# A change to a kernel

A Trainium2 kernel in Tile for eight cores. Each change is traced through the code before it is run; then its result is given, and at the end why.

## The inputs

From the reference program:

~~~python
D_MODEL = 1024
BATCH = 1
SEQ = 1024
DEPTH = 2
HEAD_DIM = 64
A_Q_HEADS = 8
A_KV_HEADS = 2
A_GROUP = A_Q_HEADS // A_KV_HEADS
WINDOW = 128
BLOCK = 128
B_HEADS = 8
A_WIDTH = A_Q_HEADS * HEAD_DIM
A_KV_WIDTH = A_KV_HEADS * HEAD_DIM
B_WIDTH = B_HEADS * HEAD_DIM
ATTN_WIDTH = A_WIDTH + B_WIDTH
ATTN_SPLITS = (A_WIDTH, A_KV_WIDTH, A_KV_WIDTH, B_WIDTH, B_WIDTH, B_WIDTH, B_HEADS, ATTN_WIDTH)
ATTN_IN = sum(ATTN_SPLITS)
REL_BUCKETS = 32
REL_MAX_EXACT = 16
REL_MAX_DIST = 128
LRU_WIDTH = D_MODEL
LRU_BLOCKS = 8
LRU_BLOCK_W = LRU_WIDTH // LRU_BLOCKS
CONV_WIDTH = 4
LRU_C = 8.0
N_ATTN_LAYERS = (DEPTH + 1) // 2
N_LRU_LAYERS = DEPTH // 2
EPS = 1e-6
kernel_name = "hybrid_swa_fox_rglru_adaln"
_drawn_inputs = setup_float32
def setup_float32(seed: int = 0) -> dict:
    key = jax.random.key(0)
    ks = jax.random.split(key, 22)
    nrm = lambda k, shape, s: jax.random.normal(k, shape, jnp.float32) * s
    a0 = jax.random.uniform(ks[19], (N_LRU_LAYERS, LRU_WIDTH), jnp.float32, 0.9, 0.999) ** (1.0 / LRU_C)
    return {
        "x": nrm(ks[0], (BATCH, SEQ, D_MODEL), 1.0),
        "c": nrm(ks[1], (BATCH, D_MODEL), 1.0),
        "rel_bias": nrm(ks[2], (REL_BUCKETS, A_Q_HEADS), 0.2),
        "norm_g": 1.0 + nrm(ks[3], (DEPTH, D_MODEL), 0.05),
        "ada_w": nrm(ks[4], (DEPTH, D_MODEL, 3 * D_MODEL), 0.3 * D_MODEL ** -0.5),
        "ada_b": nrm(ks[5], (DEPTH, 3 * D_MODEL), 0.02),
        "attn_w_in": nrm(ks[6], (N_ATTN_LAYERS, D_MODEL, ATTN_IN), D_MODEL ** -0.5),
        "attn_sinks": nrm(ks[7], (N_ATTN_LAYERS, A_Q_HEADS), 0.5),
        "attn_b_f": jax.random.uniform(ks[8], (N_ATTN_LAYERS, B_HEADS), jnp.float32, 1.0, 4.0),
        "attn_w_out": nrm(ks[9], (N_ATTN_LAYERS, ATTN_WIDTH, D_MODEL), ATTN_WIDTH ** -0.5),
        "lru_w_in": nrm(ks[10], (N_LRU_LAYERS, D_MODEL, 2 * LRU_WIDTH), D_MODEL ** -0.5),
        "lru_conv_w": nrm(ks[11], (N_LRU_LAYERS, CONV_WIDTH, LRU_WIDTH), CONV_WIDTH ** -0.5),
        "lru_conv_b": nrm(ks[12], (N_LRU_LAYERS, LRU_WIDTH), 0.02),
        "lru_w_a": nrm(ks[13], (N_LRU_LAYERS, LRU_BLOCKS, LRU_BLOCK_W, LRU_BLOCK_W), LRU_BLOCK_W ** -0.5),
        "lru_b_a": nrm(ks[14], (N_LRU_LAYERS, LRU_WIDTH), 0.02),
        "lru_w_x": nrm(ks[15], (N_LRU_LAYERS, LRU_BLOCKS, LRU_BLOCK_W, LRU_BLOCK_W), LRU_BLOCK_W ** -0.5),
        "lru_b_x": nrm(ks[16], (N_LRU_LAYERS, LRU_WIDTH), 0.02),
        "lru_lambda": jnp.log(a0) - jnp.log1p(-a0),
        "lru_w_out": nrm(ks[17], (N_LRU_LAYERS, LRU_WIDTH, D_MODEL), LRU_WIDTH ** -0.5),
        "final_g": 1.0 + nrm(ks[18], (D_MODEL,), 0.05),
    }
def setup_float32(seed=0):
    import zlib
    import numpy as np
    out = dict(_drawn_inputs(seed))
    spreads = {}
    factors = {'rel_bias': 8.0,
     'norm_g': 7.075,
     'ada_b': 2.854,
     'attn_sinks': 200.0,
     'attn_b_f': 3.761,
     'lru_conv_b': 4.899,
     'lru_b_a': 42.905,
     'lru_b_x': 36.412}
    for name, (base, spread) in spreads.items():
        noise = np.random.default_rng([zlib.crc32(name.encode()), seed]).standard_normal(out[name].shape)
        drawn = base * np.exp(spread * noise) if base else spread * noise
        out[name] = __import__('jax').numpy.asarray(drawn.astype(out[name].dtype))
    for name, factor in factors.items():
        out[name] = (out[name] * factor).astype(out[name].dtype)
    return out
def setup_inputs():
    return {k: jnp.asarray(v).astype(jnp.bfloat16) for k, v in setup_float32(0).items()}
~~~

## The kernel

This version passes the check below. Parts that the changes do not touch are left out, as marked.

~~~python
import math
import ml_dtypes
import numpy as np
import concourse.bass as bass
from concourse import mybir
from concourse.replica_groups import PhysicalAddress, get_dma_mask_from_physical, logical_to_physical_core_id
BF = mybir.dt.bfloat16
HF = mybir.dt.float16
F32 = mybir.dt.float32
AF = mybir.ActivationFunctionType
OP = mybir.AluOpType
AX = mybir.AxisListType
MESH = ("core_a", "core_b", "hbm")
RG = [list(range(8))]
NEG = -1e30
EPS = 1e-6
T1 = 131
def input_shard_spec():
    return {
        "x": (None, MESH, None),
        "rel_bias": (None, MESH),
        "ada_w": (None, None, MESH),
        "ada_b": (None, MESH),
        "attn_sinks": (None, MESH),
        "attn_b_f": (None, MESH),
    }
def _buckets():
    rel = np.arange(128)
    nf = np.maximum(rel, 1).astype(np.float32)
    large = 16 + (
        np.log(nf / np.float32(16)) / np.float32(math.log(128 / 16)) * np.float32(16)
    ).astype(np.int32)
    large = np.minimum(large, 31)
    return np.where(rel < 16, rel, large)
def _tables():
    bf = ml_dtypes.bfloat16
    ident = np.eye(128, dtype=np.float32)
# ... lines 38 to 50 left out
    per = np.zeros((8, 128, 10), np.float32)
# ... lines 52 to 59 left out
def kernel(tc, ins, outs):
    nc = tc.nc
    out = outs[0]
    V, S, G, T = nc.vector, nc.scalar, nc.gpsimd, nc.tensor
# ... lines 64 to 69 left out
    with (
        tc.sbuf_pool(name="sb", bufs=1) as P,
        tc.tile_pool(name="dr", bufs=1, space=bass.MemoryType.DRAM) as DR,
# ... lines 73 to 75 left out
    ):
        def sb(shape, dt, name, tag=None):
            return P.tile(shape, dt, name=name, tag=tag or name)
        def b2(shape, name, dt=F32):
            return PS.tile(shape, dt, name=name, tag="b2", bufs=2)
        def b1(shape, name, dt=F32):
            return PS.tile(shape, dt, name=name, tag="b1", bufs=4)
        epsb = sb([128, 1], F32, "epsb")
        V.memset(epsb[:], EPS)
        xs = sb([128, 1024], BF, "xs")
# ... lines 86 to 88 left out
        cc_ = sb([128, 8], BF, "cc")
        nc.scalar.dma_start(out=cc_[:], in_=ins["c"][0].rearrange("(p k) -> p k", p=128))
        ident, cm, cmt, trib = (pk[:, i * 128 : i * 128 + 128] for i in range(4))
# ... lines 92 to 98 left out
        W = sb([128, 8, 513], BF, "W")
        w_in = ins["attn_w_in"][0]
        kvh = pid // 4
        def wseg(eng, dst0, src0, n=64):
            eng.dma_start(
                out=W[:, :, dst0 : dst0 + n],
                in_=w_in[:, bass.ds(src0, n)].rearrange("(k p) c -> p k c", p=128),
            )
# ... lines 107 to 112 left out
        skb = sb([128, 1], BF, "skb")
        per = sb([128, 10], F32, "per")
        brow = sb([8, 2, 128], BF, "brow")
        blk = sb([8, 1024], BF, "blk")
# ... lines 117 to 133 left out
        def late_loads2():
            wseg(nc.sync, 385, pid * 64 + 2312)
            wseg(nc.sync, 449, pid * 64 + 2824)
        def late_loads3():
            nc.sync.dma_start(out=per[:], in_=t_per[bass.ds(pid, 1), :, :].rearrange("a p c -> (a p) c"))
            for i, nm in enumerate(("lru_b_a", "lru_b_x")):
                nc.sync.dma_start(out=brow[:, i, :], in_=ins[nm][0].rearrange("(g p) -> g p", p=128))
            nc.sync.dma_start(out=blk[:], in_=t_blk[:, :])
        ones_t = sb([128, 128], BF, "ones_t")
        G.memset(ones_t[:], 1.0)
        ones = ones_t[:]
        onesf_t = sb([128, 128], F32, "onesf_t")
        G.memset(onesf_t[:], 1.0)
        ones_f = onesf_t[:]
        qB = sb([128, 1024], HF, "qB")
        kB = sb([128, 1024], HF, "kB")
        qA = sb([128, 1024], HF, "qA")
        kA = sb([128, 1024], HF, "kA")
# ... lines 152 to 161 left out
        G.memset(vA[:], 2.0)
        yT = sb([128, 8, T1], HF, "yT")
        G.memset(yT[:, 0, 0:3], 0.0)
        id16 = sb([128, 128], HF, "id16")
        ident16 = id16[:]
        junk = sb([128, 1024], BF, "junk")
        junk2 = sb([128, 512], BF, "junk2")
        ss0 = sb([128, 2], F32, "ss0")
        S.activation(junk[:, 0:512], xs[:, 0:512], AF.Square, accum_out=ss0[:, 0:1])
        V.scalar_tensor_tensor(junk2[:], xs[:, 512:1024], 1.0, xs[:, 512:1024], OP.mult, OP.mult, accum_out=ss0[:, 1:2])
        csg = sb([128, 8], F32, "csg")
        V.tensor_scalar(csg[:], cc_[:], -80.0, None, OP.max)
        V.tensor_copy(id16[:], ident)
        S.activation(csg[:], csg[:], AF.Exp, scale=-1.0)
        rs0 = sb([128, 1], F32, "rs0")
        V.tensor_add(rs0[:], ss0[:, 0:1], ss0[:, 1:2])
        S.activation(rs0[:], rs0[:], AF.Ln, bias=epsb[:], scale=1.0 / 1024)
        S.activation(rs0[:], rs0[:], AF.Exp, scale=-0.5)
        V.tensor_scalar(csg[:], csg[:], 1.0, None, OP.add)
        V.reciprocal(csg[:], csg[:])
        cact = sb([128, 8], HF, "cact")
        V.tensor_mul(cact[:], csg[:], cc_[:])
        xn = sb([128, 1024], HF, "xn")
        V.tensor_scalar(xn[:, 0:512], xs[:, 0:512], rs0[:], None, OP.mult)
        V.tensor_scalar(xn[:, 512:1024], xs[:, 512:1024], rs0[:], None, OP.mult)
        pxn = b1([128, 8, 128], "pxn", HF)
        for k in range(8):
            T.transpose(pxn[:, k, :], xn[:, k * 128 : k * 128 + 128], ident16)
        xnT = [sb([128, 4, 128], HF, f"xnT{i}") for i in range(2)]
        V.tensor_copy(xnT[0][:], pxn[:, 0:4, :])
        S.copy(xnT[1][:], pxn[:, 4:8, :])
        def modulation(l, eng=None):
            pm = b1([128, 3], f"pm{l}")
            for n in range(3):
                for k in range(8):
                    T.matmul(pm[:, n : n + 1], ada[l][:, k, n * 128 : n * 128 + 128], cact[:, k : k + 1],
                             start=(k == 0), stop=False)
                T.matmul(pm[:, n : n + 1], adab[0:1, l * 384 + n * 128 : l * 384 + n * 128 + 128],
                         ones[0:1, 0:1], start=False, stop=True)
            ml = sb([128, 3], F32, f"ml{l}")
            if eng is None:
                V.tensor_copy(ml[:], pm[:])
            else:
                eng.copy(ml[:], pm[:])
            mg = sb([128, 8, 3], F32, f"mg{l}")
            return ml, mg
        ml0, mg0 = modulation(0)
        nc.sync.dma_start(out=gatef[:], in_=ml0[:, 0:1])
# ... lines 210 to 212 left out
        hxg = sb([128, 8, 24], BF, "hxg")
        with tc.collective(replica_groups=RG, shared_outs=[hr[0][:], hr[1][:], mg0[:]], sems=3) as cc:
            inc = cc.remote_dma_broadcast_einops(
                hr[0][:], xnT[0][:], remote_sem=cc.sems[0], repeat="R p k f -> S p R k f")
# ... lines 217 to 235 left out
        vecT = sb([128, 72], F32, "vecT")
        V.tensor_copy(vecT[:, 0:16], pvec[:])
        pwm = b2([128, 512], "pwm")
        for _ in range(6):
            T.matmul(pwm[:], ident, xs[:, 0:512], start=True, stop=True)
        mods = [mg0[:].rearrange("p r f -> p (r f)"), None]
# ... lines 242 to 250 left out
        def load_wo(h):
            nc.sync.dma_start(out=wo[h * 64 : h * 64 + 64, :, :],
                              in_=wov[h * 512 : h * 512 + 512, :].rearrange("(r p) c -> p r c", p=64))
        def load_win(k, half):
            nc.sync.dma_start(out=win[:, k : k + 4, half * 1024 : half * 1024 + 1024],
                              in_=ins["lru_w_in"][0, k * 128 : k * 128 + 512, half * 1024 : half * 1024 + 1024].rearrange(
                                  "(k p) c -> p k c", p=128))
# ... lines 258 to 265 left out
        KO = (0, 2, 3, 1, 4, 6, 7, 5)
        pq = [b1([128, 512], f"pq{h}") for h in range(2)]
        def proj(dst, c0, ks):
            for k in ks:
                for h in range(2):
                    T.matmul(dst[h][:], W[:, k, c0 : c0 + 128], hT[:, k, h * 512 : h * 512 + 512],
                             start=(k == KO[0]), stop=(k == KO[7]))
# ... lines 273 to 279 left out
        for g0, gn in ((0, 6), (6, 2)):
# ... lines 281 to 286 left out
            for b in range((gn + 2) // 3):
                m = min(3, gn - b * 3)
                n0 = g0 + b * 3
                pvv = pv[:, b, 0 : m * 129].rearrange("p (m c) -> p m c", c=129)
                V.tensor_scalar(z[:, n0 : n0 + m], pvv[:, :, 128], bfb[:], None, OP.add)
                V.tensor_copy(vB[:, n0 : n0 + m, 0:64], pvv[:, :, 0:64])
                V.tensor_copy(vA[:, n0 : n0 + m, 0:64], pvv[:, :, 64:128])
        eb = sb([128, 768], BF, "eb")
        for i in range(2):
            pe_ = b1([128, 384], f"pe{i}")
            T.matmul(pe_[:], rbs[:].to_broadcast([33, 128]), oh[:, i * 384 : i * 384 + 384], start=True, stop=True)
            S.copy(eb[:, i * 384 : i * 384 + 384], pe_[:])
        ed = [DR.tile([128, 384], BF, name=f"ed{i}", tag=f"ed{i}") for i in range(2)]
# ... lines 300 to 313 left out
        tbn, tbt = tb
        pvec2 = b1([128, 72], "pvec2", BF)
        T.transpose(pvec2[:], vec[:], ident[0:72, 0:72])
        V.tensor_copy(vecT[:, 16:72], pvec2[:, 16:72])
        lam = vecT[:, 16:24]
        sp = sb([128, 8], F32, "sp")
        sp2 = sb([128, 8], F32, "sp2")
        diagw = sb([128, 32, 128], BF, "diagw")
        cwb = sb([128, 32], BF, "cwb")
        cp = sb([128, 8], F32, "cp")
        cws = sb([128, 8], F32, "cws")
        lf = sb([128, 8], F32, "lf")
        S.activation(lf[:], z[:], AF.Abs)
        S.activation(lf[:], lf[:], AF.Exp, scale=-1.0)
        S.activation(lf[:], lf[:], AF.Ln, bias=1.0)
        S.activation(sp[:], lam, AF.Abs)
        S.activation(sp[:], sp[:], AF.Exp, scale=-1.0)
        S.activation(sp[:], sp[:], AF.Ln, bias=1.0)
        S.preload_act_table_set("exp_and_others")
        G.tensor_copy(cwb[:], vecT[:, 24:56])
        G.tensor_tensor(diagw[:], ident.unsqueeze(1).to_broadcast([128, 32, 128]),
                        cwb[:].unsqueeze(2).to_broadcast([128, 32, 128]), OP.mult)
        nlf = sb([128, 8], F32, "nlf")
        V.tensor_scalar(z[:], z[:], 0.0, None, OP.min)
        V.tensor_sub(nlf[:], lf[:], z[:])
        exc = sb([128, 8], F32, "exc")
        V.memset(exc[:, 0:1], 0.0)
        V.tensor_tensor_scan(exc[:, 1:8], nlf[:, 0:7], nlf[:, 0:7], 0.0, OP.add, OP.bypass)
        pkk = [b1([128, 512], f"pkk{h}") for h in range(2)]
        proj(pkk, 128, KO[0:4])
        pF = b1([128, 8], "pF")
        T.matmul(pF[:], tri, nlf[:], start=True, stop=False)
        T.matmul(pF[:], ones_f, exc[:], start=False, stop=True)
        nF = sb([128, 8], F32, "nF")
        V.tensor_scalar(nF[:], pF[:], 1.0 / 64, None, OP.mult)
        aug = sb([128, 8, 3], HF, "aug")
        for i in range(3):
# ... lines 351 to 354 left out
        for h in range(2):
            pa = b1([128, 512], f"pa{h}")
            for i in range(4):
                T.matmul(pa[64:67, i * 128 : i * 128 + 128], aug[:, h * 4 + i, :], ident16, start=True, stop=True)
            if h == 0:
                V.tensor_copy(kB[64:67, 0:512], pa[64:67, :])
            else:
                S.copy(kB[64:67, 512:1024], pa[64:67, :])
        proj(pkk, 128, KO[7:8])
        for h in range(2):
            hs_ = slice(h * 512, h * 512 + 512)
            hr_ = slice(512 - h * 512, 1024 - h * 512)
            S.copy(kA[64:128, hs_], pkk[h][64:128, :])
            V.tensor_copy(kB[0:64, hr_], pkk[1 - h][0:64, :])
        def halo():
            hxm = sb([128, 24, 8], F32, "hxm")
            V.tensor_tensor(hxm[:], hxg[:].rearrange("p r c -> p c r"),
                            per[:, 0:8].unsqueeze(1).to_broadcast([128, 24, 8]), OP.mult)
            hxs = sb([128, 24], F32, "hxs")
            V.tensor_reduce(hxs[:], hxm[:], AX.X, OP.add)
            V.tensor_copy(xT[:, :, 0:3], hxs[:].rearrange("p (k t) -> p k t", t=3))
            V.tensor_scalar(sp2[:], lam, 0.0, -1.0, OP.min, OP.mult)
            V.tensor_add(sp[:], sp[:], sp2[:])
            V.tensor_scalar(cp[:], sp[:], -4.0, None, OP.mult)
            V.tensor_reduce(cws[:], vecT[:, 24:56].rearrange("p (j k) -> p k j", j=4), AX.X, OP.add)
        def late_consts():
            V.scalar_tensor_tensor(gs[1][:], mods[1][:, 8:16], 1.0, vecT[:, 8:16], OP.add, OP.mult)
        mr = sb([128, 8], F32, "mr")
        mA = sb([128, 8], HF, "mA")
        mB = sb([128, 8], HF, "mB")
        skf = sb([128, 1], F32, "skf")
        V.tensor_copy(skf[:], skb[:])
        es = sb([128, 8], F32, "es")
        def max_row(m_t, hf, dst, row, eng):
            pm_ = b1([128, 512], f"pmx{row}_{hf}")
            for i in range(4):
                T.matmul(pm_[row : row + 1, i * 128 : i * 128 + 128], m_t[:, hf * 4 + i : hf * 4 + i + 1], ident16,
                         start=True, stop=True)
            if eng is S:
                S.copy(dst[row : row + 1, hf * 512 : hf * 512 + 512], pm_[row : row + 1, :])
            else:
                V.tensor_copy(dst[row : row + 1, hf * 512 : hf * 512 + 512], pm_[row : row + 1, :])
        def nat_a(hf):
            sA = b2([128, 4, 256], f"sA{hf}")
            for i in range(4):
                n = hf * 4 + i
                if n == 0:
                    T.matmul(sA[:, 0, 0:128], ident, tbn[:, 0:1].to_broadcast([128, 128]), start=True, stop=True)
                    T.matmul(sA[:, 0, 128:256], qA[:, 0:128], kA[:, 0:128], start=True, stop=False)
                    T.matmul(sA[:, 0, 128:256], ident, tbn[:, 128:256], start=False, stop=True)
                else:
                    T.matmul(sA[:, i, :], qA[:, n * 128 : n * 128 + 128],
                             kA[:, n * 128 - 128 : n * 128 + 128], start=True, stop=False)
                    T.matmul(sA[:, i, :], ident, tbn[:], start=False, stop=True)
            hs_ = slice(hf * 4, hf * 4 + 4)
            V.tensor_reduce(mr[:, hs_], sA[:], AX.X, OP.max)
            V.tensor_scalar(mA[:, hs_], mr[:, hs_], skf[:], 1.0 / 64, OP.max, OP.mult)
        mrB = sb([128, 8], F32, "mrB")
        def nat_b(n):
            w = n * 128 + 128
            sB = b1([128, 512], f"sB{n}") if n < 4 else b2([128, 1024], f"sB{n}")
            for c0 in range(0, w, 512):
                c1 = min(w, c0 + 512)
                last = c1 == w
                T.matmul(sB[:, c0:c1], qB[:, n * 128 : n * 128 + 128], kB[:, c0:c1], start=True, stop=not last)
                if last:
                    T.matmul(sB[:, w - 128 : w], ident, cm, start=False, stop=True)
            V.tensor_reduce(mrB[:, n : n + 1], sB[:, 0:w], AX.X, OP.max)
# ... lines 423 to 438 left out
        def pv_a(hf):
            oA = b1([128, 4, 65], f"oA{hf}")
            for i in range(4):
                n = hf * 4 + i
                if n > 0:
                    T.matmul(oA[:, i, :], pA[:, n - 1, 128:256], vA[:, n - 1, :], start=True, stop=False)
                T.matmul(oA[:, i, :], pA[:, n, 0:128], vA[:, n, :], start=(n == 0), stop=True)
            dd = den[:, hf * 4 : hf * 4 + 4]
            V.scalar_tensor_tensor(dd, es[:, hf * 4 : hf * 4 + 4], 2.0, oA[:, :, 64], OP.mult, OP.add)
            V.reciprocal(dd, dd)
            V.tensor_tensor(y[:, hf * 4 : hf * 4 + 4, 0:64], oA[:, :, 0:64],
                            dd.unsqueeze(2).to_broadcast([128, 4, 64]), OP.mult)
# ... lines 451 to 468 left out
        def pv_b(hq):
            oB = b1([128, 4, 65], f"oB{hq}")
            for i in range(4):
                n = hq * 4 + i
                for j in range(n + 1):
                    T.matmul(oB[:, i, :], pB[hq][:, j, i * 128 : i * 128 + 128], vB[:, j, :], start=(j == 0), stop=(j == n))
            dd = den[:, 8 + hq * 4 : 12 + hq * 4]
            V.reciprocal(dd, oB[:, :, 64])
            V.tensor_tensor(y[:, hq * 4 : hq * 4 + 4, 64:128], oB[:, :, 0:64],
                            dd.unsqueeze(2).to_broadcast([128, 4, 64]), OP.mult)
        sg = sb([128, 1024], F32, "sg")
        pg = {}
        def gate_mm(h, k0, n):
            if k0 == 0:
                pg[h] = b1([128, 512], f"pg{h}")
            for k in range(k0, k0 + n):
                T.matmul(pg[h][:], W[:, k, 385:513], hT[:, k, h * 512 : h * 512 + 512], start=(k == 0), stop=(k == 7))
            if k0 + n == 8:
                S.activation(sg[:, h * 512 : h * 512 + 512], pg[h][:], AF.Tanh, scale=0.5)
        def gate_out(h):
            hs_ = slice(h * 512, h * 512 + 512)
            V.scalar_tensor_tensor(sg[:, hs_], sg[:, hs_], 1.0, pg[h][:], OP.add, OP.mult)
        sgv = sg[:].rearrange("p (n f) -> p n f", n=8)
        def gated_y1(h):
            py = b1([128, 4, 128], f"py{h}", HF)
            for i in range(4):
                T.transpose(py[:, i, :], y[:, h * 4 + i, :], ident16)
            return py
        def gated_y2(h, py):
            m = 4 - h
            V.tensor_tensor(yT[:, h * 4 + 1 : h * 4 + 1 + m, 0:3], py[:, 0:m, 125:128],
                            sgv[:, h * 4 : h * 4 + m, 125:128], OP.mult)
            V.tensor_tensor(yT[:, h * 4 : h * 4 + 4, 3:T1], py[:], sgv[:, h * 4 : h * 4 + 4], OP.mult)
        def warm(n):
            for _ in range(n):
                T.matmul(pwm1[:], ident, xs[:, 0:512], start=True, stop=True)
# ... lines 505 to 544 left out
        pv_b(0)
        pwm1 = b1([128, 512], "pwm1")
        warm(3)
        py1 = gated_y1(1)
        gated_y2(1, py1)
        gated_y2(0, gated_y1(0))
        ml1, mg1 = modulation(1, S)
        mods[1] = mg1[:].rearrange("p r f -> p (r f)")
        S.preload_act_table_set("natural_log_exp_and_others")
        x1g = sb([128, 8, T1 + 1], HF, "x1g", "dB")
        warm(5)
        lwo = sb([128, 8, 1024], BF, "lwo", "hT")
        yr = sb([128, 8, T1], HF, "yr")
        with tc.collective(replica_groups=RG, shared_outs=[mg1[:], yr[:]], sems=2) as cc:
            inc = cc.remote_dma_broadcast_einops(
                yr[:], yT[:], remote_sem=cc.sems[0], rearrange="R p S f -> S p R f"
# ... lines 561 to 568 left out
        for k in range(0, 8, 4):
            nc.sync.dma_start(out=lwo[:, k : k + 4, :],
                              in_=ins["lru_w_out"][0, k * 128 : k * 128 + 512, :].rearrange("(k p) c -> p k c", p=128))
        bw = sb([128, 16], F32, "bw")
        x1 = sb([128, 8, T1], F32, "x1", "W")
        sq = sb([128, 8, T1], BF, "sq", "kA")
        pss = b1([128, T1], "pss")
        def stat(g0):
            for k in range(g0, g0 + 2):
                T.matmul(pss[:], ones, sq[:, k, :], start=(k == 0), stop=(k == 7))
        for k in range(8):
            po = b1([128, T1], f"po{k}")
            for r in range(8):
                T.matmul(po[:], wo[:, r, k * 128 : k * 128 + 128], yr[:, r, :], start=(r == 0), stop=(r == 7))
            V.scalar_tensor_tensor(x1[:, k, :], po[:], mods[0][:, 16 + k : 17 + k], xT[:, k, :], OP.mult, OP.add)
            if k == 1:
                late_consts()
                V.tensor_copy(x1g[:, :, T1], mods[1][:, 0:8])
                S.mul(x1g[:, 0, 0:T1], x1[:, 0, :], gs[1][:, 0:1])
            if k:
                S.mul(x1g[:, k, 0:T1], x1[:, k, :], gs[1][:, k : k + 1])
            if k % 2:
                V.tensor_tensor(sq[:, k - 1 : k + 1, :], x1[:, k - 1 : k + 1, :], x1[:, k - 1 : k + 1, :], OP.mult)
            if k % 2 and k > 1:
                stat(k - 3)
        xr = sb([128, 8, T1], HF, "xr", "xnT0")
        xc = sb([128, 8, 128], BF, "xc", "y")
        thr = sb([128, 8, 128], F32, "thr", "pA")
        thi = sb([128, 8, 128], F32, "thi", "pB0")
        gt = sb([128, 8, 128], F32, "gt")
        sg2 = sb([128, 8, 128], HF, "sg2")
        a = sb([128, 8, 128], F32, "a", "ada0")
        L = sb([128, 8, 128], F32, "L", "pB1")
        thL = sb([128, 8, 128], F32, "thL")
        u = sb([128, 8, 128], F32, "u", "ada1")
        w_ = sb([128, 8, 128], F32, "w_")
        bz = sb([128, 8, 128], F32, "bz", "hr0")
        cpr = sb([128, 8, 128], HF, "cpr", "hr1")
        rs1 = sb([128, T1], F32, "rs1")
        G.memset(bz[:], 0.0)
        def px_mm(px, g0, ks):
            for gg in range(2):
                for k in ks:
                    g = g0 + gg
                    T.matmul(px[:, gg, 0 : T1 + 1], win[:, k, g * 128 : g * 128 + 128], x1g[:, k, :],
                             start=(k == 0), stop=(k == 7))
        hb = sb([128, 8], F32, "hb")
        cbv = sb([128, 8], F32, "cbv")
        def px_out(px, g0):
            p_ = slice(g0, g0 + 2)
            V.tensor_tensor(xr[:, p_, :], px[:, :, 0:T1], rs1[:].unsqueeze(1).to_broadcast([128, 2, T1]), OP.mult)
            V.tensor_scalar(hb[:, p_], px[:, :, T1], per[:, 9:10], None, OP.mult)
            V.tensor_tensor(cbv[:, p_], px[:, :, T1], cws[:, p_], OP.mult)
            V.scalar_tensor_tensor(xr[:, p_, 0:3], xr[:, p_, 0:3], per[:, 8:9],
                                   hb[:, p_].unsqueeze(2).to_broadcast([128, 2, 3]), OP.mult, OP.add)
            V.tensor_add(cbv[:, p_], cbv[:, p_], vecT[:, 56 + g0 : 58 + g0])
        def conv(h):
            pc = b1([128, 4, 128], f"pc{h}")
            for gg in range(4):
                g = h * 4 + gg
                for j in range(4):
                    T.matmul(pc[:, gg, :], diagw[:, j * 8 + g, :], xr[:, g, j : j + 128], start=(j == 0), stop=(j == 3))
            V.tensor_tensor(xc[:, h * 4 : h * 4 + 4, :], pc[:],
                            cbv[:, h * 4 : h * 4 + 4].unsqueeze(2).to_broadcast([128, 4, 128]), OP.add)
        def rgates(h):
            for i, dst in ((0, thr), (1, thi)):
                pw = b1([128, 4, 128], f"pw{h}{i}")
                pwf = pw[:].rearrange("p g t -> p (g t)")
                T.matmul(pwf, brow[:, i, :], blk[:, h * 512 : h * 512 + 512], start=True, stop=False, skip_group_check=True)
                for gg in range(4):
                    g = h * 4 + gg
                    T.matmul(pw[:, gg, :], wab[:, i, g, :], xc[:, g, :], start=False, stop=True, skip_group_check=True)
                S.activation(dst[:, h * 4 : h * 4 + 4, :], pw[:], AF.Tanh, scale=0.5)
        def gmm(pg2, g0):
            for gg in range(2):
                g = 8 + g0 + gg
                for k in range(8):
                    T.matmul(pg2[:, (g0 // 2) % 2, gg * 129 : gg * 129 + 129], win[:, k, g * 128 : g * 128 + 128],
                             x1g[:, k, 3 : T1 + 1], start=(k == 0), stop=(k == 7))
        def gout1(pg2, h):
            s_ = slice(h * 4, h * 4 + 4)
            pv_ = pg2[:, :, 0:258].rearrange("p b (i c) -> p b i c", c=129)
            V.tensor_copy(bw[:, 8 + h * 4 : 12 + h * 4].rearrange("p (b i) -> p b i", b=2), pv_[:, :, :, 128])
            V.tensor_tensor(gt[:, s_, :].rearrange("p (b i) c -> p b i c", b=2), pv_[:, :, :, 0:128],
                            rs1[:, 3:T1].unsqueeze(1).unsqueeze(1).to_broadcast([128, 2, 2, 128]), OP.mult)
            G.tensor_tensor(gt[:, s_, :], gt[:, s_, :],
                            bw[:, 8 + h * 4 : 12 + h * 4].unsqueeze(2).to_broadcast([128, 4, 128]), OP.add)
        def gout2(h):
            s_ = slice(h * 4, h * 4 + 4)
            S.activation(sg2[:, s_, :], gt[:, s_, :], AF.Tanh, scale=0.5)
        def gout3(h):
            s_ = slice(h * 4, h * 4 + 4)
            V.scalar_tensor_tensor(sg2[:, s_, :], sg2[:, s_, :], 1.0, gt[:, s_, :], OP.add, OP.mult)
        def lru1(h):
            s_ = slice(h * 4, h * 4 + 4)
            V.scalar_tensor_tensor(L[:, s_, :], thr[:, s_, :], 1.0, cp[:, s_].unsqueeze(2).to_broadcast([128, 4, 128]),
                                   OP.add, OP.mult)
            S.activation(a[:, s_, :], L[:, s_, :], AF.Exp)
            S.activation(thL[:, s_, :], L[:, s_, :], AF.Tanh)
            S.activation(u[:, s_, :], L[:, s_, :], AF.Exp, scale=2.0)
            G.tensor_scalar(thi[:, s_, :], thi[:, s_, :], 1.0, None, OP.add)
            G.tensor_tensor(w_[:, s_, :], thi[:, s_, :], xc[:, s_, :], OP.mult)
        def lru2(h):
            s_ = slice(h * 4, h * 4 + 4)
            def flat(t):
                return t[:, s_, :].rearrange("p g t -> p (g t)")
            V.tensor_copy(bz[:, s_, 0], a[:, s_, 0])
            V.memset(a[:, s_, 0:1], 0.0)
            V.tensor_tensor_scan(flat(cpr), flat(a), flat(bz), 0.0, OP.mult, OP.add)
            V.scalar_tensor_tensor(u[:, s_, :], u[:, s_, :], 1.0, thL[:, s_, :], OP.add, OP.mult)
        px = [b2([128, 2, 512], f"px{i}") for i in range(2)]
        px_mm(px[0], 0, range(6))
        stat(6)
        S.activation(rs1[:], pss[:], AF.Ln, bias=epsb[:], scale=1.0 / 1024)
        S.activation(rs1[:], rs1[:], AF.Exp, scale=-0.5)
        S.preload_act_table_set("exp_and_others")
        px_mm(px[0], 0, range(6, 8))
        px_out(px[0], 0)
        px_mm(px[1], 2, range(8))
        px_out(px[1], 2)
        px.append(b2([128, 2, 512], "px2"))
        px_mm(px[2], 4, range(8))
        px_out(px[2], 4)
        conv(0)
        px.append(b2([128, 2, 512], "px3"))
        px_mm(px[3], 6, range(8))
        px_out(px[3], 6)
        rgates(0)
        lru1(0)
        pg2 = [b2([128, 2, 512], "pg20")]
        gmm(pg2[0], 0)
        conv(1)
        gmm(pg2[0], 2)
        rgates(1)
        lru2(0)
        lru1(1)
        pg2.append(b2([128, 2, 512], "pg21"))
        gmm(pg2[1], 4)
        gmm(pg2[1], 6)
        gout1(pg2[0], 0)
        lru2(1)
        pkt = sb([128, 2, 8], F32, "pkt")
        V.tensor_scalar(pkt[:, 0, :], cpr[:, :, 127], per[:, 8:9], None, OP.mult)
        gout1(pg2[1], 1)
        S.preload_act_table_set("sqrt_and_others")
        hs = sb([128, 8, 128], F32, "hs", "thL")
        for h in range(2):
            s_ = slice(h * 4, h * 4 + 4)
            S.activation(u[:, s_, :], u[:, s_, :], AF.Sqrt, scale=-0.0625)
        S.preload_act_table_set("exp_and_others")
        for h in range(2):
            s_ = slice(h * 4, h * 4 + 4)
            V.tensor_tensor(u[:, s_, :], u[:, s_, :], w_[:, s_, :], OP.mult)
            V.tensor_tensor_scan(hs[:, s_, :].rearrange("p g t -> p (g t)"), a[:, s_, :].rearrange("p g t -> p (g t)"),
                                 u[:, s_, :].rearrange("p g t -> p (g t)"), 0.0, OP.mult, OP.add)
        gout2(0)
        gout2(1)
        S.preload_act_table_set("sqrt_and_others")
        V.tensor_copy(pkt[:, 1, :], hs[:, :, 127])
        pkg = sb([128, 8, 2, 8], F32, "pkg")
        with tc.collective(replica_groups=RG, shared_outs=[pkg[:]], sems=1) as cc:
            inc = cc.remote_dma_broadcast_einops(
                pkg[:].rearrange("p r a g -> p r (a g)"), pkt[:].rearrange("p a g -> p (a g)"),
                remote_sem=cc.sems[0], repeat="R p f -> S p R f"
            )
            cc.wait_inc(cc.sems[0], inc, acquire=[pkg[:]])
        s1 = sb([128, 8, 128], HF, "s1", "w_")
        s2 = sb([128, 8, 128], HF, "s2", "xn")
        prs = [b1([128, 2, 128], f"pr{i}") for i in range(4)]
        for h in range(2):
            s_ = slice(h * 4, h * 4 + 4)
            gout3(h)
            V.tensor_tensor(s1[:, s_, :], hs[:, s_, :], sg2[:, s_, :], OP.mult)
            for n in range(8):
                for g in range(h * 4, h * 4 + 4):
                    T.matmul(prs[n // 2][:, n % 2, :], lwo[:, g, n * 128 : n * 128 + 128], s1[:, g, :],
                             start=(n % 2 == 0 and g == 0), stop=False, skip_group_check=True)
        V.tensor_tensor(s2[:], cpr[:], sg2[:], OP.mult)
        cs = sb([128, 8, 8], F32, "cs")
        cah = sb([128, 2, 8, 8], F32, "cah")
        V.tensor_copy(cah[:], pkg[:].rearrange("p r a g -> p a g r"))
        V.tensor_tensor_scan(cs[:].rearrange("p g r -> p (g r)"), cah[:, 0].rearrange("p g r -> p (g r)"),
                             cah[:, 1].rearrange("p g r -> p (g r)"), 0.0, OP.mult, OP.add)
        V.tensor_tensor(cs[:], cs[:], per[:, 0:8].unsqueeze(1).to_broadcast([128, 8, 8]), OP.mult)
        cy = sb([128, 8], F32, "cy")
        V.tensor_reduce(cy[:], cs[:], AX.X, OP.add)
        y2 = sb([128, 8, 128], HF, "y2", "xnT0")
        for g in range(8):
            V.tensor_scalar(y2[:, g, :], s2[:, g, :], cy[:, g : g + 1], None, OP.mult)
        x2 = sb([128, 8, 128], F32, "x2", "gt")
        xf = sb([128, 8, 128], HF, "xf", "sg")
        sq2 = sb([128, 8, 128], BF, "sq2", "y")
        oo = sb([128, 1024], BF, "oo", "win")
        g1 = mods[1][:, 16:24]
        for i in range(4):
            for n in (2 * i, 2 * i + 1):
                for g in range(8):
                    T.matmul(prs[i][:, n % 2, :], lwo[:, g, n * 128 : n * 128 + 128], y2[:, g, :],
                             start=False, stop=(g == 7), skip_group_check=True)
        ps2 = b2([128, 1], "ps2")
        pts = []
        for i in range(4):
            p_ = slice(2 * i, 2 * i + 2)
            for n in (2 * i, 2 * i + 1):
                V.scalar_tensor_tensor(x2[:, n, :], prs[i][:, n % 2, :], g1[:, n : n + 1], x1[:, n, 3:T1], OP.mult, OP.add)
            S.activation(sq2[:, p_, :], x2[:, p_, :], AF.Square)
            V.tensor_tensor(xf[:, p_, :], x2[:, p_, :],
                            vecT[:, 64 + 2 * i : 66 + 2 * i].unsqueeze(2).to_broadcast([128, 2, 128]), OP.mult)
            if i % 2 == 0:
                pts.append(b1([128, 4, 128], f"pt{i // 2}", HF))
            for n in (2 * i, 2 * i + 1):
                T.matmul(ps2[:], sq2[:, n, :], ones[:, 0:1], start=(n == 0), stop=(n == 7))
            for n in (2 * i, 2 * i + 1):
                T.transpose(pts[-1][:, n % 4, :], xf[:, n, :], ident16)
        rs2 = sb([128, 1], F32, "rs2")
        S.activation(rs2[:], ps2[:], AF.Sqrt, bias=epsb[:], scale=1.0 / 1024)
        V.reciprocal(rs2[:], rs2[:])
        S.mul(oo[:, 0:512], pts[0][:].rearrange("p n t -> p (n t)"), rs2[:])
        V.tensor_scalar(oo[:, 512:1024], pts[1][:].rearrange("p n t -> p (n t)"), rs2[:], None, OP.mult)
        nc.sync.dma_start(out=out[0, 0:128, :], in_=oo[:])
        ev = wo
        with tc.collective(replica_groups=RG, shared_outs=[ev[:, 0:7, :]], sems=7) as cc:
            for arm in tc.SwitchCoreId([mybir.EngineType.Pool], n=256):
                rank = arm.logical % 8
                phys = [logical_to_physical_core_id(arm.logical - rank + r, arm.node_id_4) for r in range(8)]
                if rank == 0:
                    cc.wait_entry_barrier(synchronizes=[ev[:, 0:7, :]])
                    for r in range(1, 8):
                        cc.wait_inc(cc.sems[r - 1], get_dma_mask_from_physical(phys[r], phys[0]).bit_count(),
                                    acquire=[ev[:, r - 1, :]])
                else:
                    dst = PhysicalAddress.from_phys(phys[0], node_id=arm.node_id_4)
                    cc.remote_dma(ev[:, rank - 1, :], oo[:], remote_sem=cc.sems[rank - 1], pid=dst.pnc,
# ... lines 802 to 806 left out
~~~

## The check

Each version is built for the chip and then run in the instruction-level simulator with its race detector on. The run must end, and the outputs must be finite and agree with the reference within bounds. A version can fail by a data race, a semaphore race, a deadlock, NaN or inf, wrong values, a read of memory that it has not written, or a refusal by the build. The simulator fills memory that was never written with NaN and refuses most reads of bytes that still belong to an earlier tile. Tile gives a tile its slot at its first write; tiles of one tag take their slots in the order in which the code first writes them, while other ready work may be reordered; a deadlock over slots is found when the kernel is built.

## Change 1, to the kernel above

~~~diff
--- before.py
+++ after.py
@@ -142,6 +142,8 @@
         ones_t = sb([128, 128], BF, "ones_t")
         G.memset(ones_t[:], 1.0)
         ones = ones_t[:]
+        mean_t = sb([128, 128], BF, "mean_t")
+        G.memset(mean_t[:], 1.0 / 1024)
         onesf_t = sb([128, 128], F32, "onesf_t")
         G.memset(onesf_t[:], 1.0)
         ones_f = onesf_t[:]
@@ -174,8 +176,8 @@
         V.tensor_copy(id16[:], ident)
         S.activation(csg[:], csg[:], AF.Exp, scale=-1.0)
         rs0 = sb([128, 1], F32, "rs0")
-        V.tensor_add(rs0[:], ss0[:, 0:1], ss0[:, 1:2])
-        S.activation(rs0[:], rs0[:], AF.Ln, bias=epsb[:], scale=1.0 / 1024)
+        V.tensor_scalar(rs0[:], ss0[:, 0:1], ss0[:, 1:2], 1.0 / 1024, OP.add, OP.mult)
+        S.activation(rs0[:], rs0[:], AF.Ln, bias=epsb[:])
         S.activation(rs0[:], rs0[:], AF.Exp, scale=-0.5)
         V.tensor_scalar(csg[:], csg[:], 1.0, None, OP.add)
         V.reciprocal(csg[:], csg[:])
@@ -322,6 +324,7 @@
         cwb = sb([128, 32], BF, "cwb")
         cp = sb([128, 8], F32, "cp")
         cws = sb([128, 8], F32, "cws")
+        cw3 = sb([128, 8, 3], F32, "cw3")
         lf = sb([128, 8], F32, "lf")
         S.activation(lf[:], z[:], AF.Abs)
         S.activation(lf[:], lf[:], AF.Exp, scale=-1.0)
@@ -377,7 +380,12 @@
             V.tensor_add(sp[:], sp[:], sp2[:])
             V.tensor_scalar(cp[:], sp[:], -4.0, None, OP.mult)
             V.tensor_reduce(cws[:], vecT[:, 24:56].rearrange("p (j k) -> p k j", j=4), AX.X, OP.add)
+            for t in range(3):
+                V.tensor_reduce(cw3[:, :, t], vecT[:, 24 : 48 - 8 * t].rearrange("p (j k) -> p k j", k=8), AX.X, OP.add)
+            V.tensor_scalar(cw3[:], cw3[:], per[:, 9:10], None, OP.mult)
+        g1q = sb([128, 8], F32, "g1q")
         def late_consts():
+            V.tensor_scalar(g1q[:], mods[1][:, 16:24], 0.25, None, OP.mult)
             V.scalar_tensor_tensor(gs[1][:], mods[1][:, 8:16], 1.0, vecT[:, 8:16], OP.add, OP.mult)
         mr = sb([128, 8], F32, "mr")
         mA = sb([128, 8], HF, "mA")
@@ -575,7 +583,7 @@
         pss = b1([128, T1], "pss")
         def stat(g0):
             for k in range(g0, g0 + 2):
-                T.matmul(pss[:], ones, sq[:, k, :], start=(k == 0), stop=(k == 7))
+                T.matmul(pss[:], mean_t[:], sq[:, k, :], start=(k == 0), stop=(k == 7))
         for k in range(8):
             po = b1([128, T1], f"po{k}")
             for r in range(8):
@@ -602,6 +610,7 @@
         thL = sb([128, 8, 128], F32, "thL")
         u = sb([128, 8, 128], F32, "u", "ada1")
         w_ = sb([128, 8, 128], F32, "w_")
+        hs = sb([128, 8, 128], F32, "hs")
         bz = sb([128, 8, 128], F32, "bz", "hr0")
         cpr = sb([128, 8, 128], HF, "cpr", "hr1")
         rs1 = sb([128, T1], F32, "rs1")
@@ -612,16 +621,17 @@
                     g = g0 + gg
                     T.matmul(px[:, gg, 0 : T1 + 1], win[:, k, g * 128 : g * 128 + 128], x1g[:, k, :],
                              start=(k == 0), stop=(k == 7))
-        hb = sb([128, 8], F32, "hb")
         cbv = sb([128, 8], F32, "cbv")
+        cor = sb([128, 8, 3], F32, "cor")
         def px_out(px, g0):
             p_ = slice(g0, g0 + 2)
             V.tensor_tensor(xr[:, p_, :], px[:, :, 0:T1], rs1[:].unsqueeze(1).to_broadcast([128, 2, T1]), OP.mult)
-            V.tensor_scalar(hb[:, p_], px[:, :, T1], per[:, 9:10], None, OP.mult)
-            V.tensor_tensor(cbv[:, p_], px[:, :, T1], cws[:, p_], OP.mult)
-            V.scalar_tensor_tensor(xr[:, p_, 0:3], xr[:, p_, 0:3], per[:, 8:9],
-                                   hb[:, p_].unsqueeze(2).to_broadcast([128, 2, 3]), OP.mult, OP.add)
-            V.tensor_add(cbv[:, p_], cbv[:, p_], vecT[:, 56 + g0 : 58 + g0])
+            V.tensor_copy(bw[:, p_], px[:, :, T1])
+        def conv_bias(h):
+            s_ = slice(h * 4, h * 4 + 4)
+            G.tensor_tensor(cor[:, s_, :], cw3[:, s_, :], bw[:, s_].unsqueeze(2).to_broadcast([128, 4, 3]), OP.mult)
+            G.tensor_tensor(cbv[:, s_], bw[:, s_], cws[:, s_], OP.mult)
+            G.tensor_tensor(cbv[:, s_], cbv[:, s_], vecT[:, 56 + h * 4 : 60 + h * 4], OP.add)
         def conv(h):
             pc = b1([128, 4, 128], f"pc{h}")
             for gg in range(4):
@@ -630,6 +640,8 @@
                     T.matmul(pc[:, gg, :], diagw[:, j * 8 + g, :], xr[:, g, j : j + 128], start=(j == 0), stop=(j == 3))
             V.tensor_tensor(xc[:, h * 4 : h * 4 + 4, :], pc[:],
                             cbv[:, h * 4 : h * 4 + 4].unsqueeze(2).to_broadcast([128, 4, 128]), OP.add)
+            V.tensor_tensor(xc[:, h * 4 : h * 4 + 4, 0:3], xc[:, h * 4 : h * 4 + 4, 0:3], cor[:, h * 4 : h * 4 + 4, :],
+                            OP.add)
         def rgates(h):
             for i, dst in ((0, thr), (1, thi)):
                 pw = b1([128, 4, 128], f"pw{h}{i}")
@@ -659,71 +671,80 @@
         def gout3(h):
             s_ = slice(h * 4, h * 4 + 4)
             V.scalar_tensor_tensor(sg2[:, s_, :], sg2[:, s_, :], 1.0, gt[:, s_, :], OP.add, OP.mult)
-        def lru1(h):
+        def flat(t, h):
+            return t[:, h * 4 : h * 4 + 4, :].rearrange("p g t -> p (g t)")
+        def lru_L(h):
             s_ = slice(h * 4, h * 4 + 4)
             V.scalar_tensor_tensor(L[:, s_, :], thr[:, s_, :], 1.0, cp[:, s_].unsqueeze(2).to_broadcast([128, 4, 128]),
                                    OP.add, OP.mult)
+        def lru_w(h):
+            s_ = slice(h * 4, h * 4 + 4)
+            if h:
+                V.scalar_tensor_tensor(w_[:, s_, :], thi[:, s_, :], 1.0, xc[:, s_, :], OP.add, OP.mult)
+                return
+            G.tensor_tensor(w_[:, s_, :], thi[:, s_, :], xc[:, s_, :], OP.mult)
+            G.tensor_tensor(w_[:, s_, :], w_[:, s_, :], xc[:, s_, :], OP.add)
+        def lru_exp(h):
+            s_ = slice(h * 4, h * 4 + 4)
             S.activation(a[:, s_, :], L[:, s_, :], AF.Exp)
-            S.activation(thL[:, s_, :], L[:, s_, :], AF.Tanh)
+            S.activation(thL[:, s_, :], L[:, s_, :], AF.Tanh, scale=-1.0)
             S.activation(u[:, s_, :], L[:, s_, :], AF.Exp, scale=2.0)
-            G.tensor_scalar(thi[:, s_, :], thi[:, s_, :], 1.0, None, OP.add)
-            G.tensor_tensor(w_[:, s_, :], thi[:, s_, :], xc[:, s_, :], OP.mult)
-        def lru2(h):
-            s_ = slice(h * 4, h * 4 + 4)
-            def flat(t):
-                return t[:, s_, :].rearrange("p g t -> p (g t)")
+        def lru_u(h):
+            s_ = slice(h * 4, h * 4 + 4)
             V.tensor_copy(bz[:, s_, 0], a[:, s_, 0])
             V.memset(a[:, s_, 0:1], 0.0)
-            V.tensor_tensor_scan(flat(cpr), flat(a), flat(bz), 0.0, OP.mult, OP.add)
             V.scalar_tensor_tensor(u[:, s_, :], u[:, s_, :], 1.0, thL[:, s_, :], OP.add, OP.mult)
+            G.tensor_scalar(u[:, s_, :], u[:, s_, :], 0.5, None, OP.pow)
+        def lru_h(h):
+            s_ = slice(h * 4, h * 4 + 4)
+            V.tensor_tensor(u[:, s_, :], u[:, s_, :], w_[:, s_, :], OP.mult)
+            V.tensor_tensor_scan(flat(hs, h), flat(a, h), flat(u, h), 0.0, OP.mult, OP.add)
+        def lru_p(h):
+            V.tensor_tensor_scan(flat(cpr, h), flat(a, h), flat(bz, h), 0.0, OP.mult, OP.add)
         px = [b2([128, 2, 512], f"px{i}") for i in range(2)]
         px_mm(px[0], 0, range(6))
         stat(6)
-        S.activation(rs1[:], pss[:], AF.Ln, bias=epsb[:], scale=1.0 / 1024)
+        S.activation(rs1[:], pss[:], AF.Ln, bias=epsb[:])
         S.activation(rs1[:], rs1[:], AF.Exp, scale=-0.5)
         S.preload_act_table_set("exp_and_others")
         px_mm(px[0], 0, range(6, 8))
         px_out(px[0], 0)
         px_mm(px[1], 2, range(8))
         px_out(px[1], 2)
+        conv_bias(0)
         px.append(b2([128, 2, 512], "px2"))
         px_mm(px[2], 4, range(8))
         px_out(px[2], 4)
-        conv(0)
         px.append(b2([128, 2, 512], "px3"))
         px_mm(px[3], 6, range(8))
         px_out(px[3], 6)
+        conv_bias(1)
+        conv(0)
+        conv(1)
         rgates(0)
-        lru1(0)
+        lru_w(0)
+        rgates(1)
+        lru_L(0)
+        lru_exp(0)
+        lru_L(1)
+        lru_exp(1)
+        lru_w(1)
         pg2 = [b2([128, 2, 512], "pg20")]
         gmm(pg2[0], 0)
-        conv(1)
         gmm(pg2[0], 2)
-        rgates(1)
-        lru2(0)
-        lru1(1)
+        lru_u(0)
+        lru_u(1)
+        gout1(pg2[0], 0)
+        gout2(0)
+        lru_h(0)
         pg2.append(b2([128, 2, 512], "pg21"))
         gmm(pg2[1], 4)
         gmm(pg2[1], 6)
-        gout1(pg2[0], 0)
-        lru2(1)
+        lru_p(0)
+        lru_h(1)
+        lru_p(1)
         pkt = sb([128, 2, 8], F32, "pkt")
         V.tensor_scalar(pkt[:, 0, :], cpr[:, :, 127], per[:, 8:9], None, OP.mult)
-        gout1(pg2[1], 1)
-        S.preload_act_table_set("sqrt_and_others")
-        hs = sb([128, 8, 128], F32, "hs", "thL")
-        for h in range(2):
-            s_ = slice(h * 4, h * 4 + 4)
-            S.activation(u[:, s_, :], u[:, s_, :], AF.Sqrt, scale=-0.0625)
-        S.preload_act_table_set("exp_and_others")
-        for h in range(2):
-            s_ = slice(h * 4, h * 4 + 4)
-            V.tensor_tensor(u[:, s_, :], u[:, s_, :], w_[:, s_, :], OP.mult)
-            V.tensor_tensor_scan(hs[:, s_, :].rearrange("p g t -> p (g t)"), a[:, s_, :].rearrange("p g t -> p (g t)"),
-                                 u[:, s_, :].rearrange("p g t -> p (g t)"), 0.0, OP.mult, OP.add)
-        gout2(0)
-        gout2(1)
-        S.preload_act_table_set("sqrt_and_others")
         V.tensor_copy(pkt[:, 1, :], hs[:, :, 127])
         pkg = sb([128, 8, 2, 8], F32, "pkg")
         with tc.collective(replica_groups=RG, shared_outs=[pkg[:]], sems=1) as cc:
@@ -732,57 +753,62 @@
                 remote_sem=cc.sems[0], repeat="R p f -> S p R f"
             )
             cc.wait_inc(cc.sems[0], inc, acquire=[pkg[:]])
-        s1 = sb([128, 8, 128], HF, "s1", "w_")
+        gout1(pg2[1], 1)
+        gout2(1)
+        S.preload_act_table_set("natural_log_exp_and_others")
+        pwm2 = b1([128, 512], "pwm2")
+        T.matmul(pwm2[:, 0:128], ones_f, u[:, 4, :], start=True, stop=True)
+        for _ in range(12):
+            T.matmul(pwm2[:], ident, xs[:, 0:512], start=True, stop=True)
+        s1 = sb([128, 8, 128], HF, "s1")
         s2 = sb([128, 8, 128], HF, "s2", "xn")
-        prs = [b1([128, 2, 128], f"pr{i}") for i in range(4)]
+        y1 = sb([128, 8, 128], HF, "y1", "xnT0")
         for h in range(2):
             s_ = slice(h * 4, h * 4 + 4)
             gout3(h)
-            V.tensor_tensor(s1[:, s_, :], hs[:, s_, :], sg2[:, s_, :], OP.mult)
-            for n in range(8):
-                for g in range(h * 4, h * 4 + 4):
-                    T.matmul(prs[n // 2][:, n % 2, :], lwo[:, g, n * 128 : n * 128 + 128], s1[:, g, :],
-                             start=(n % 2 == 0 and g == 0), stop=False, skip_group_check=True)
-        V.tensor_tensor(s2[:], cpr[:], sg2[:], OP.mult)
+            V.tensor_tensor(s2[:, s_, :], cpr[:, s_, :], sg2[:, s_, :], OP.mult)
+            (V if h else G).tensor_tensor(s1[:, s_, :], hs[:, s_, :], sg2[:, s_, :], OP.mult)
         cs = sb([128, 8, 8], F32, "cs")
         cah = sb([128, 2, 8, 8], F32, "cah")
         V.tensor_copy(cah[:], pkg[:].rearrange("p r a g -> p a g r"))
         V.tensor_tensor_scan(cs[:].rearrange("p g r -> p (g r)"), cah[:, 0].rearrange("p g r -> p (g r)"),
                              cah[:, 1].rearrange("p g r -> p (g r)"), 0.0, OP.mult, OP.add)
         V.tensor_tensor(cs[:], cs[:], per[:, 0:8].unsqueeze(1).to_broadcast([128, 8, 8]), OP.mult)
-        cy = sb([128, 8], F32, "cy")
-        V.tensor_reduce(cy[:], cs[:], AX.X, OP.add)
-        y2 = sb([128, 8, 128], HF, "y2", "xnT0")
-        for g in range(8):
-            V.tensor_scalar(y2[:, g, :], s2[:, g, :], cy[:, g : g + 1], None, OP.mult)
+        cy = sb([128, 8], HF, "cy")
+        with nc.allow_low_precision("carry multiplies fp16 rows"):
+            V.tensor_reduce(cy[:], cs[:], AX.X, OP.add)
+        for h in range(2):
+            s_ = slice(h * 4, h * 4 + 4)
+            V.tensor_tensor(s2[:, s_, :], s2[:, s_, :], cy[:, s_].unsqueeze(2).to_broadcast([128, 4, 128]), OP.mult)
+            V.tensor_tensor(y1[:, s_, :], s2[:, s_, :], s1[:, s_, :], OP.add)
         x2 = sb([128, 8, 128], F32, "x2", "gt")
         xf = sb([128, 8, 128], HF, "xf", "sg")
         sq2 = sb([128, 8, 128], BF, "sq2", "y")
         oo = sb([128, 1024], BF, "oo", "win")
-        g1 = mods[1][:, 16:24]
-        for i in range(4):
+        prs = [b1([128, 2, 128], f"pr{i}") for i in range(4)]
+        for i, h in ((0, 0), (1, 0), (0, 1), (1, 1), (2, 0), (2, 1), (3, 0), (3, 1)):
             for n in (2 * i, 2 * i + 1):
-                for g in range(8):
-                    T.matmul(prs[i][:, n % 2, :], lwo[:, g, n * 128 : n * 128 + 128], y2[:, g, :],
-                             start=False, stop=(g == 7), skip_group_check=True)
+                for g in range(4 * h, 4 * h + 4):
+                    T.matmul(prs[i][:, n % 2, :], lwo[:, g, n * 128 : n * 128 + 128], y1[:, g, :],
+                             start=(g == 0 and n % 2 == 0), stop=(g == 7), skip_group_check=True)
         ps2 = b2([128, 1], "ps2")
         pts = []
         for i in range(4):
             p_ = slice(2 * i, 2 * i + 2)
             for n in (2 * i, 2 * i + 1):
-                V.scalar_tensor_tensor(x2[:, n, :], prs[i][:, n % 2, :], g1[:, n : n + 1], x1[:, n, 3:T1], OP.mult, OP.add)
+                V.scalar_tensor_tensor(x2[:, n, :], prs[i][:, n % 2, :], g1q[:, n : n + 1], x1[:, n, 3:T1], OP.mult, OP.add)
             S.activation(sq2[:, p_, :], x2[:, p_, :], AF.Square)
             V.tensor_tensor(xf[:, p_, :], x2[:, p_, :],
                             vecT[:, 64 + 2 * i : 66 + 2 * i].unsqueeze(2).to_broadcast([128, 2, 128]), OP.mult)
             if i % 2 == 0:
                 pts.append(b1([128, 4, 128], f"pt{i // 2}", HF))
             for n in (2 * i, 2 * i + 1):
-                T.matmul(ps2[:], sq2[:, n, :], ones[:, 0:1], start=(n == 0), stop=(n == 7))
+                T.matmul(ps2[:], sq2[:, n, :], mean_t[:, 0:1], start=(n == 0), stop=(n == 7))
             for n in (2 * i, 2 * i + 1):
                 T.transpose(pts[-1][:, n % 4, :], xf[:, n, :], ident16)
         rs2 = sb([128, 1], F32, "rs2")
-        S.activation(rs2[:], ps2[:], AF.Sqrt, bias=epsb[:], scale=1.0 / 1024)
-        V.reciprocal(rs2[:], rs2[:])
+        S.activation(rs2[:], ps2[:], AF.Ln, bias=epsb[:])
+        S.activation(rs2[:], rs2[:], AF.Exp, scale=-0.5)
         S.mul(oo[:, 0:512], pts[0][:].rearrange("p n t -> p (n t)"), rs2[:])
         V.tensor_scalar(oo[:, 512:1024], pts[1][:].rearrange("p n t -> p (n t)"), rs2[:], None, OP.mult)
         nc.sync.dma_start(out=out[0, 0:128, :], in_=oo[:])
~~~

### Trace

1. Hunks in order.
   - `mean_t`: bf16 [128,128] of 1/1024, filled by G.
   - `rs0`: the sum and the 1/1024 move into one V op.
   - `cw3`: [128,8,3], filled in `halo()`. `g1q` = 0.25·gate, filled in `late_consts()`.
   - `stat`: `mean_t` replaces `ones`.
   - `hs`: own tag, no longer `thL`.
   - `px_out`: `hb` and the masking of `xr[..., 0:3]` go. `bw[:, 0:8]`, `cor` and `conv_bias` come.
   - `conv`: a second add on `xc[..., 0:3]`.
   - `lru1`/`lru2`: split, tanh of -L, G `pow` for ScalarE Sqrt.
   - Tail: `pwm2`, `s1` with its own tag, `y1` on tag `xnT0`, fp16 `cy`, one projection into `prs`, Ln/Exp for `rs2`.

2. Mean scaling. 1/1024 is a power of two, so bf16 holds it exactly. `ps2` and `pss` become means and both Ln calls drop `scale`. `rs0` computes (ss0[0]+ss0[1])·(1/1024) with a [128,1] fp32 pointer and an immediate, then Ln with `epsb`. The final Exp at -0.5 equals the former Sqrt and reciprocal. All three agree.

3. Does rank 0 still zero-pad the convolution without the `per[:, 8:9]` multiply?
   - The old line made the first three columns xr·per8 + b·per9, where b is `px[:, :, T1]`, and `cbv` adds b times all four taps. Zero padding there needs xr = -b, so per8=0 and per9=-1 on rank 0, and 1 and 0 elsewhere. `_tables` is partly left out, but the old formula and the use of per8 on `pkt` force this.
   - On rank 0 the halo of `xT` is `hxg` times `per[:, 0:8]`. That same mask selects the incoming carry in `cs`, so it must be all zero on rank 0.
   - `G.memset(yT[:, 0, 0:3], 0.0)` sends zeros to destination 0. `gated_y2(0)` writes halo slots 1..4 and `gated_y2(1)` slots 5..7, so slot 0 stays zero.
   - `x1[..., 0:3]` = 0, `x1g` there = 0, `px` there = 0, and rs1 = (1e-6)^-0.5 = 1000, finite. `xr` is 0. The removed multiply had nothing left to mask.

4. Is the tap correction indexed correctly? Output t uses `xr[t+j]`, so padded taps are j < 3-t. `vecT[:, 24 : 48 - 8 * t]` has 24, 16, 8 columns; with k=8, j is 3, 2, 1. Tap j of group g is column 24+8j+g, as `diagw[:, j * 8 + g, :]` uses. Times per9 and b, `cor` is minus the surplus bias. On other ranks it is zero.

5. Who writes before the first reads? `px_out(px[0],0)` and `px_out(px[1],2)` write `bw[:, 0:4]` before `conv_bias(0)`; calls 4 and 6 write `bw[:, 4:8]` before `conv_bias(1)`. `gout1` uses columns 8:16, so nothing overlaps. `cw3` is filled beside `cws` in the same `halo()`, whose call was already needed before `cws`. `g1q` is filled at k=1, after `mods[1]` is assigned. G touches only SBUF here; `px` is read by V, which keeps the Trainium skill's PSUM rule that GpSimd has no access.

6. Recurrence scale. L ≤ 0 because `cp` = -4·softplus and thr+1 ≥ 0. u = (exp(2L)+1)·tanh(-L) = 1-exp(2L) ≥ 0, so `pow` 0.5 takes no negative base. The old Sqrt gave 0.25 of that. Now `hs`, `pkt[:, 1]`, `cs` and `cy` are 4 times larger while `cpr` is unchanged. `y1` = cpr·sg2·cy + hs·sg2 is 4 times larger in both terms, and `g1q` restores it. fp16 range: normalised activations leave ample room below 65504. `cy` in fp16 is inside `allow_low_precision`.

7. Order around `a`. `lru_u` copies `a[:, s_, 0]` to `bz`, then zeroes it. `lru_h` and `lru_p` scan afterwards, so each group's scan restarts at its first element. `bz` is cleared by G beforehand. `lru_w(0)` gives thi·xc + xc, and `lru_w(1)` gives (thi+1)·xc: equal. `xc` is corrected in `conv` before `rgates` and `lru_w`. Tile tracks these cross-engine dependencies, the G-to-G ones included.

8. Could PSUM slots deadlock? Tag b1 has four: pss, po, pc0, pc1, four pw, pwm2, pr0..3, pt0, pt1. Each pw leaves after its Tanh. `pwm2` has no reader and is free after its last matmul; its fp32 matmul reads `u[:, 4, :]`, written by `lru_h(1)`. `pt0` needs pr0's slot, freed by the V reads at i=0; `pt1` needs pr1's, read at i=1, before i=2. All pr matmuls precede the transposes on T. Tag b2: px2 follows `px_out(px[0])`, pg20 follows px2's read, pg21 follows px3's read, ps2 takes pg20's slot after `gout1(pg2[0], 0)`. No cycle.

9. Accumulation in `prs`. For i=0, h=0: n=0, g=0 starts and clears the bank's bits; n=1, g=0 does not start and overwrites its clear columns. Then i=1, h=0; then i=0, h=1 adds g=4..7, stopping at g=7. Pair (3,1) ends likewise. Each bank gets one start, issued before its other writes, so no partial sum is cleared.

10. SBUF tags. `y1` (2048 bytes) takes the slot of `xr` (2096), whose last reads are in `conv`. `s2` follows `xn`, `x2` follows `gt` after `gout3`, `sq2` follows `xc` after `lru_w(1)`. `hs` no longer waits on `thL`. Growth is about 4096+2048+256 plus small tiles, some 6.5 KiB. The total cannot be formed with allocations left out; the visible large tiles do not by themselves exceed the limit.

11. Does moving `gout1(pg2[1], 1)` below the collective tie the wait to local work? The send needs only `pkt`, from `cpr` and `hs`; neither depends on `gt`. `pkg` keeps its own slot and semaphore count. Nothing the peers wait for lies behind the wait.

12. No fault is established. The riskiest new access is the unmasked `xr[..., 0:3]` in `conv` on rank 0, closed by `G.memset(yT[:, 0, 0:3], 0.0)` together with the `per[:, 0:8]` mask. What remains open is the unformed space total and G `pow`, on which the Trainium skill does not say. The forecast is a pass.

Verdict before the run: it passes the check (chance of passing: 82 in 100).

### Result

The version was refused by the build.

~~~text
AssertionError: tensor_scalar on nc.gpsimd: op0=pow and op1=bypass must each be one of bypass, add, subtract, mult, max, min, is_equal, is_gt, is_ge, is_le, is_lt, the Pool engine's TENSOR_SCALAR op set (neuron-cc: NCC_IXCG966 "Instruction engine check failed (Pool)"; a bit-vector op pair is a Vector-engine-only form there, NCC_IBIR766). not_equal and the bit-vector ops run on nc.vector.tensor_scalar; divide, pow, mod and abs_max on neither engine's tensor_scalar
~~~

## Trying a fix

The message says that `tensor_scalar` on `nc.gpsimd` got `op0=pow`, which is outside the Pool op set, and that `pow` runs on neither engine's `tensor_scalar`. The change brought it in as the last line of `lru_u`: `G.tensor_scalar(u[:, s_, :], u[:, s_, :], 0.5, None, OP.pow)`, in place of the ScalarE Sqrt. No other printed line uses `OP.pow`. A repair has to supply the root of 1-exp(2L) at unit scale, since `g1q` already carries the 0.25. Moving the line to V would meet the same refusal. Ln followed by Exp would meet Ln(0) wherever L rounds to 0. ScalarE Sqrt needs no special case at 0, and the negated `thL` leaves no minus sign to supply. It needs the sqrt table set around the two calls, with the exp set back before `gout2(0)`.

~~~diff
--- before.py
+++ after.py
@@ -695,5 +695,5 @@
             V.memset(a[:, s_, 0:1], 0.0)
             V.scalar_tensor_tensor(u[:, s_, :], u[:, s_, :], 1.0, thL[:, s_, :], OP.add, OP.mult)
-            G.tensor_scalar(u[:, s_, :], u[:, s_, :], 0.5, None, OP.pow)
+            S.activation(u[:, s_, :], u[:, s_, :], AF.Sqrt)
         def lru_h(h):
             s_ = slice(h * 4, h * 4 + 4)
@@ -733,6 +733,8 @@
         gmm(pg2[0], 0)
         gmm(pg2[0], 2)
+        S.preload_act_table_set("sqrt_and_others")
         lru_u(0)
         lru_u(1)
+        S.preload_act_table_set("exp_and_others")
         gout1(pg2[0], 0)
         gout2(0)
~~~

No `pow` remains, and Sqrt with the same two table preloads stood in the passing version. Its input is never negative, and its result keeps the fourfold scale that `g1q` expects. No tile is added, so slots and space are as in change 1. The build stopped early, so the roughly 6.5 KiB of growth, the moved PSUM tiles and the fp16 `cy` are still untested. Those hidden faults weigh more than the patch itself. Chance of passing: 82 in 100.

The patched version passed the check.

The run confirms that the version builds and passes the simulator check; it was not run on a chip. The patch cures the fault. It gives up the root on GpSimd, so ScalarE again does Sqrt between two table-set switches. Sqrt needs its table set active, but whether the two explicit preloads are needed was not tested: the Trainium skill's ScalarE page has the back end insert the loads that activations need.

## Why change 1 failed

An ALU op is legal only for an engine and an instruction form together. The builder keeps its own list for Pool's `tensor_scalar`; the rule comes from the message alone. It is a rule on the op, so fp32 operands in SBUF and a base that is not negative do not help. Before the change the root was a ScalarE activation, and the Pool `tensor_scalar` in `lru1` used only `OP.add`.

On a chip. The build refuses this version, so no program exists and nothing reaches a chip.

The trace in hindsight. Step 12 went wrong: it leaves G `pow` open and still forecasts a pass. Step 6 had looked only at the sign of the base ("so `pow` 0.5 takes no negative base"), and no step tested whether the op is legal for `tensor_scalar` on that engine. The exact op set is not in the printed code; only the message gives it.

The printed code did give a warning: the other visible Pool `tensor_scalar` and `tensor_tensor` calls use add or mult, and this line is the only `OP.pow`. An op that no other printed line of the kernel uses deserved to be weighed as a possible build refusal.

The patched version keeps the other changes and passes, which agrees with steps 3 to 5, 8 and 9 in simulation and settles the space total that step 10 left unformed.

To carry over. When a change moves a function such as a square root to another engine as an ALU op, check that the op is allowed for that engine in that very instruction form; a sound operand range does not make the instruction legal.
